# A change to a kernel

A Trainium2 kernel in Tile. Each change is traced through the code before it is run; then its result is given, and at the end why.

## The inputs

From the reference program:

~~~python
D_MODEL = 2048
BATCH = 1
SEQ = 1024
DEPTH = 2
D_MIX = D_MODEL
EPS = 1e-6
SWA_HEAD_DIM = 64
SWA_HEADS = D_MIX // 2 // SWA_HEAD_DIM
SWA_KV_HEADS = 4
SWA_GROUP = SWA_HEADS // SWA_KV_HEADS
SWA_WIDTH = SWA_HEADS * SWA_HEAD_DIM
SWA_KV_WIDTH = SWA_KV_HEADS * SWA_HEAD_DIM
WINDOW = 128
ROT_DIM = SWA_HEAD_DIM // 4
ROPE_THETA = 500000.0
SG_WIDTH = D_MIX // 4
SG_GROUPS = 8
SG_GROUP_DIM = SG_WIDTH // SG_GROUPS
SG_CHUNK = 128
GLA_HEADS = 4
GLA_WIDTH = D_MIX // 4
GLA_DV = GLA_WIDTH // GLA_HEADS
GLA_DK = GLA_DV // 2
GLA_KEY_WIDTH = GLA_HEADS * GLA_DK
GLA_GATE_RANK = 16
GLA_GATE_TAU = 16.0
GLA_CHUNK = 64
IN_SIZES = (SWA_WIDTH, SWA_KV_WIDTH, SWA_KV_WIDTH,
            SG_WIDTH, SG_WIDTH,
            GLA_KEY_WIDTH, GLA_KEY_WIDTH, GLA_WIDTH,
            GLA_GATE_RANK,
            D_MIX)
IN_PROJ_WIDTH = SWA_WIDTH + 2 * SWA_KV_WIDTH + 2 * SG_WIDTH + 2 * GLA_KEY_WIDTH + GLA_WIDTH + GLA_GATE_RANK + D_MIX
_drawn_inputs = setup_inputs
def setup_inputs(seed: int = 0) -> dict:
    key = jax.random.key(seed)
    ks = jax.random.split(key, 17)
    nrm = jax.random.normal
    f32 = jnp.float32
    x = nrm(ks[0], (BATCH, SEQ, D_MODEL), f32)
    c = nrm(ks[1], (BATCH, D_MODEL), f32)
    positions = jax.random.randint(ks[2], (BATCH, 1), 0, 4096, dtype=jnp.int32) + jnp.arange(SEQ, dtype=jnp.int32)[None, :]
    w_mod = nrm(ks[3], (DEPTH, D_MODEL, 3 * D_MODEL), f32) * (0.5 * D_MODEL ** -0.5)
    b_mod = 0.01 * nrm(ks[4], (DEPTH, 3 * D_MODEL), f32)
    g_pre = 1.0 + 0.05 * nrm(ks[5], (DEPTH, D_MODEL), f32)
    g_post = 1.0 + 0.05 * nrm(ks[6], (DEPTH, D_MODEL), f32)
    w_in = nrm(ks[7], (DEPTH, D_MODEL, IN_PROJ_WIDTH), f32) * (D_MODEL ** -0.5)
    w_out = nrm(ks[8], (DEPTH, D_MIX, D_MODEL), f32) * (D_MIX ** -0.5)
    swa_sinks = 0.5 * nrm(ks[9], (DEPTH, SWA_HEADS), f32)
    sg_w = nrm(ks[10], (DEPTH, SG_GROUPS, SG_CHUNK, SG_CHUNK), f32) * (SG_CHUNK ** -0.5)
    sg_b = 1.0 + 0.1 * nrm(ks[11], (DEPTH, SG_GROUPS, SG_CHUNK), f32)
    sg_ln_g = 1.0 + 0.05 * nrm(ks[12], (DEPTH, SG_WIDTH), f32)
    sg_ln_b = 0.02 * nrm(ks[13], (DEPTH, SG_WIDTH), f32)
    gla_w_gate_up = nrm(ks[14], (DEPTH, GLA_GATE_RANK, GLA_KEY_WIDTH), f32) * (GLA_GATE_RANK ** -0.5)
    gla_b_gate = 0.1 * nrm(ks[15], (DEPTH, GLA_KEY_WIDTH), f32)
    gla_norm_g = 1.0 + 0.05 * nrm(ks[16], (DEPTH, GLA_DV), f32)
    return {'x': x, 'c': c, 'positions': positions, 'w_mod': w_mod, 'b_mod': b_mod,
            'g_pre': g_pre, 'g_post': g_post, 'w_in': w_in, 'w_out': w_out, 'swa_sinks': swa_sinks,
            'sg_w': sg_w, 'sg_b': sg_b, 'sg_ln_g': sg_ln_g, 'sg_ln_b': sg_ln_b,
            'gla_w_gate_up': gla_w_gate_up, 'gla_b_gate': gla_b_gate, 'gla_norm_g': gla_norm_g}
def setup_inputs(seed=0):
    import zlib
    import numpy as np
    out = dict(_drawn_inputs(seed))
    spreads = {}
    factors = {'b_mod': 3.028,
     'g_post': 2.672,
     'swa_sinks': 8.0,
     'sg_b': 2.753,
     'sg_ln_g': 7.894,
     'sg_ln_b': 33.546,
     'gla_b_gate': 3.668,
     'gla_norm_g': 3.72}
    for name, (base, spread) in spreads.items():
        noise = np.random.default_rng([zlib.crc32(name.encode()), seed]).standard_normal(out[name].shape)
        drawn = base * np.exp(spread * noise) if base else spread * noise
        out[name] = __import__('jax').numpy.asarray(drawn.astype(out[name].dtype))
    for name, factor in factors.items():
        out[name] = (out[name] * factor).astype(out[name].dtype)
    return out
~~~

## The kernel

This version passes the check below. Parts that the changes do not touch are left out, as marked.

~~~python
from collections import deque
from contextlib import ExitStack
import concourse.bass as bass
import concourse.tile as tile
from concourse import mybir
from concourse.masks import make_identity
from concourse._compat import with_exitstack
F32 = mybir.dt.float32
F32R = mybir.dt.float32r
BF16 = mybir.dt.bfloat16
I32 = mybir.dt.int32
U8 = mybir.dt.uint8
AF = mybir.ActivationFunctionType
ALU = mybir.AluOpType
AX = mybir.AxisListType
PSUM = bass.MemoryType.PSUM
DRAM = bass.MemoryType.DRAM
P = 128
D = 2048
SEQ = 1024
DEPTH = 2
NH = 2
H = SEQ // NH
NT = H // P
NK = D // P
KC = 2
EPS = 1e-6
GROUPS = ("kcq", "q0", "cv", "q1", "zc", "sv", "su", "zb", "za0", "za1")
LAG = {"s": (3, 4), "e": 14, "t": (3, 5)}
GELU_C = 0.7978845608028654
CAP = -640.0
PRIO = 300
WM0 = 9
@with_exitstack
def hybrid_kernel(ctx: ExitStack, tc: tile.TileContext, a, y_out):
    nc = tc.nc
    const = ctx.enter_context(tc.tile_pool(name="const", bufs=1))
    dram = ctx.enter_context(tc.tile_pool(name="dram", bufs=1, space=DRAM))
    act_p = ctx.enter_context(tc.tile_pool(name="act", bufs=16))
    wraw_p = ctx.enter_context(tc.tile_pool(name="wraw", bufs=2))
    whl_p = ctx.enter_context(tc.tile_pool(name="whl", bufs=3))
    t2_p = ctx.enter_context(tc.tile_pool(name="t2", bufs=4))
    sm = ctx.enter_context(tc.tile_pool(name="sm", bufs=2))
    pj = ctx.enter_context(tc.tile_pool(name="pj", bufs=6, space=PSUM))
    mx = ctx.enter_context(tc.tile_pool(name="mx", bufs=2, space=PSUM))
    pools = {}
    V, S, G, PE = nc.vector, nc.scalar, nc.gpsimd, nc.tensor
    def load(out, in_):
        nc.sync.dma_start(out=out, in_=in_)
    def urgent():
        return tc.high_priority(offset=PRIO)
    clock = [0]
    lanes = {}
    def start(name, gen):
        lanes.setdefault(name, [deque(), None, 0])[0].append(gen)
    def step(lane):
        if lane[1] is None:
            if not lane[0]:
                return False
            lane[1] = lane[0].popleft()
        try:
            lane[2] = clock[0] + next(lane[1])
        except StopIteration:
            lane[1] = None
            lane[2] = clock[0]
        return True
    def tick():
        clock[0] += 1
        for lane in lanes.values():
            while (lane[1] is not None or lane[0]) and lane[2] <= clock[0]:
                step(lane)
    def drain(name, until=lambda: False):
        lane = lanes.get(name)
        while lane is not None and not until() and step(lane):
            pass
    def hold(shape=(P, 512), dt=F32):
        return pools["hold"].tile(list(shape), dt, tag="hold", name="hold")
    def t2(shape=(P, 512), dt=F32):
        return t2_p.tile(list(shape), dt, tag="t2", name="t2")
    def junk_tile():
        return sm.tile([P, 512], BF16, tag="junk", name="junk", bufs=1)
    def io_tile():
        return pools["q"].tile([P, 512], F32, tag="q", name="q")
    def mxt():
        return mx.tile([P, 512], F32, tag="mx", name="mx")
    def pjt():
        return pj.tile([P, 512], F32, tag="pj", name="pj")
    def col(n, name):
        return sm.tile([P, n], F32, tag=name, name=name)
    ident = const.tile([P, P], F32, name="ident")
    make_identity(nc, ident)
    ones = const.tile([P, P], F32, name="ones")
    V.memset(ones, 1.0)
    amask = const.tile([P, 2, P], F32, name="amask")
    pmask = const.tile([P, P], U8, name="pmask")
    gmask = const.tile([P, 3, P], U8, name="gmask")
    fcol = const.tile([P, 2], F32, name="fcol")
    load(fcol, a["k_fcol"])
    def rsqrt(out, src, n):
        i = sm.tile([P, n], I32, tag="rq_i", name="rq_i")
        V.tensor_scalar(i, src.bitcast(I32), 1, None, ALU.logical_shift_right)
        V.tensor_scalar(i, i, -1.0, 1597463007.0, ALU.mult, ALU.add)
        yv = i.bitcast(F32)
        for it in range(3):
            w = sm.tile([P, n], F32, tag="rq_w", name="rq_w")
            V.tensor_tensor(w, yv, yv, ALU.mult)
            V.scalar_tensor_tensor(w, w, -0.5, src, ALU.mult, ALU.mult)
            dst = out if it == 2 else sm.tile([P, n], F32, tag="rq_y", name="rq_y")
            V.scalar_tensor_tensor(dst, w, 1.5, yv, ALU.add, ALU.mult)
            yv = dst
    craw = const.tile([P, NK], F32, name="craw")
    load(craw, a["c"])
    sc = const.tile([P, NK], F32, name="sc")
    S.activation(sc, craw, AF.Tanh, scale=0.5)
    V.scalar_tensor_tensor(sc, sc, 1.0, craw, ALU.add, ALU.mult)
    V.tensor_scalar(sc, sc, 0.5, None, ALU.mult)
    cs_d = [[dram.tile([P, H], F32, name=f"cs{h}_{k}") for k in range(2)] for h in range(NH)]
# ... lines 118 to 149 left out
    acol = [const.tile([P, NK], F32, name=f"acol{l}") for l in range(DEPTH)]
    bcol = [const.tile([P, NK], F32, name=f"bcol{l}") for l in range(DEPTH)]
    mb = [const.tile([P, 2, NK], F32, name=f"mb{l}") for l in range(DEPTH)]
    gpc = [const.tile([P, NK], F32, name=f"gpc{l}") for l in range(DEPTH)]
    gate_d = [[dram.tile([P, 512], F32, name=f"gate{l}_{n}") for n in range(4)] for l in range(DEPTH)]
# ... lines 155 to 172 left out
    def mod_chunk(l, c):
        acc = pools["ma"].tile([P, 512], F32, tag="ma", name="ma")
        ws = []
        def fetch(k):
            w = pools["wm"].tile([P, 512], F32, tag="wm", name="wm")
            load(w, a["w_mod"][l, c, :, k])
            ws.append(w)
# ... lines 180 to 204 left out
    rstd = {}
    xsrc = {}
    x1_d = [[dram.tile([4, P, NT, P], F32, name=f"x1_{h}_{n}") for n in range(4)] for h in range(NH)]
    def x_tile(l, h, j):
        return a["x"][h, j] if l == 0 else x1_d[h][j // 4][j % 4]
    def x_row(l, h, n, t):
        src = a["x"][h, 4 * n:4 * n + 4] if l == 0 else x1_d[h][n]
        return src[:, :, t].rearrange("j p c -> p j c")
    def x_stats(h, tile_of):
        ss = sm.tile([P, NT, NK], F32, tag="xss", name="xss", bufs=1)
        for j in range(NK):
            xt = tile_of()
            load(xt, x_tile(0, h, j))
            for t in range(NT):
                junk = junk_tile()
                S.activation(junk[:, 0:P], xt[:, t], AF.Square, accum_out=ss[:, t, j:j + 1])
            yield 4
        finish_stats(0, h, ss)
    def finish_stats(l, h, ss):
        tot = col(NT, "xtot")
        V.tensor_reduce(tot, ss, AX.X, ALU.add)
        V.tensor_scalar(tot, tot, 1.0 / D, EPS, ALU.mult, ALU.add)
        r = const.tile([P, NT], F32, name=f"rstd{l}_{h}")
        rsqrt(r, tot, NT)
        rstd[l, h] = r
    def split(v):
        s = act_p.tile([P, 2, 512], F32R, tag="act", name="act")
        S.copy(s[:, 0], v)
        V.tensor_tensor(s[:, 1], v, s[:, 0].bitcast(F32), ALU.subtract)
        return s
    def h_scale(l, h, xt, eng=V):
        eng.tensor_tensor(xt, xt, rstd[l, h].unsqueeze(2).broadcast_to([P, NT, P]), ALU.mult)
    def h_fill(l, h, j, xt):
        pt = mxt()
        for t in range(NT):
            PE.transpose(pt[:, t * P:(t + 1) * P], xt[:, t], ident)
        v = t2()
        V.tensor_scalar(v, pt, acol[l][:, j:j + 1], bcol[l][:, j:j + 1], ALU.mult, ALU.add)
        return split(v)
    def h_filler(l, h, slots):
        xs = []
        def fetch():
            if len(xs) < NK:
                xt = io_tile().rearrange("p (t c) -> p t c", t=NT)
                load(xt, x_tile(l, h, len(xs)))
                xs.append(xt)
        for _ in range(3):
            fetch()
        h_scale(l, h, xs[0])
        def on_k(k):
            with urgent():
                fetch()
                if k + 1 < NK:
                    h_scale(l, h, xs[k + 1])
                slots.append(h_fill(l, h, k, xs[k]))
        return on_k
    wsrc = []
    wat = [0]
# ... lines 263 to 265 left out
    def w_load():
        if wat[0] < len(wsrc):
            src, cols = wsrc[wat[0]]
            wat[0] += 1
            if deep and wat[0] % 2:
                raw = pools["pt"].tile([P, KC, cols], F32, tag="PT", name="wraw2")
            else:
                raw = wraw_p.tile([P, KC, cols], F32, tag="wraw", name="wraw")
            load(raw, src)
            raws.append(raw)
    def w_split():
        if raws:
            raw = raws.popleft()
            hl = whl_p.tile([P, 2] + list(raw.shape[1:]), F32R, tag="whl", name="whl")
            S.copy(hl[:, 0], raw)
            V.tensor_tensor(hl[:, 1], raw, hl[:, 0].bitcast(F32), ALU.subtract)
            ready.append(hl)
            w_load()
    def w_take():
        with urgent():
            w_split()
        return ready.popleft()
    def mm_f(ps, hl, k2, m, slot, k):
        c = slice(m * P, (m + 1) * P)
        whi, wlo = hl[:, 0, k2, c], hl[:, 1, k2, c]
        PE.matmul(ps, lhsT=whi, rhs=slot[:, 0], start=(k == 0), stop=False)
        PE.matmul(ps, lhsT=whi, rhs=slot[:, 1], start=False, stop=False)
        PE.matmul(ps, lhsT=wlo, rhs=slot[:, 0], start=False, stop=(k == NK - 1))
    def mm_t(ps, hl, k2, t, slot, k):
        c = slice(t * P, (t + 1) * P)
        whi, wlo = hl[:, 0, k2], hl[:, 1, k2]
        PE.matmul(ps, lhsT=slot[:, 0, c], rhs=whi, start=(k == 0), stop=False)
        PE.matmul(ps, lhsT=slot[:, 0, c], rhs=wlo, start=False, stop=False)
        PE.matmul(ps, lhsT=slot[:, 1, c], rhs=whi, start=False, stop=(k == NK - 1))
    def group(mm, which, cols, slots, on_k=None):
        ps = [pjt()[:, 0:cols] for _ in which]
        for kc in range(NK // KC):
            hl = w_take()
            for k2 in range(KC):
                k = kc * KC + k2
                for m, w in enumerate(which):
                    mm(ps[m], hl, k2, w, slots[k], k)
                    tick()
                if on_k is not None:
                    on_k(k)
        return ps
    def proj_f(cols, slots, on_k=None):
        return group(mm_f, range(cols // P), 512, slots, on_k)
    def proj_t(cols, slots, on_k=None, toks=range(NT)):
        return group(mm_t, toks, cols, slots, on_k)
    swap = [i + 8 if i < 8 else i - 8 if i < 16 else i for i in range(32)]
    def att():
        return pools["at"].tile([P, 512], F32, tag="at", name="at")
    def rope(dst, raw, cst):
        sh = att()
        V.stream_shuffle(sh, raw, swap)
        V.tensor_tensor(dst, raw, cst[0], ALU.mult)
        V.tensor_tensor(sh, sh, cst[1], ALU.mult)
        V.tensor_tensor(dst, dst, sh, ALU.add)
    def silu2(dst, ps):
        t = t2()
        S.activation(t, ps, AF.Tanh, scale=0.5)
        V.scalar_tensor_tensor(dst, t, 1.0, ps, ALU.add, ALU.mult)
    def gelu2(dst, ps):
        x = t2()
        u = t2()
        with urgent():
            S.copy(x, ps)
        S.activation(u, x, AF.Square)
        V.tensor_scalar(u, u, 0.044715, 1.0, ALU.mult, ALU.add)
        V.tensor_tensor(u, u, x, ALU.mult)
        S.activation(u, u, AF.Tanh, scale=GELU_C)
        V.scalar_tensor_tensor(dst, u, 1.0, x, ALU.add, ALU.mult)
    y_d = [[dram.tile([P, 512], F32, name=f"y{h}_{j}") for j in range(NK)] for h in range(NH)]
    state = {}
    vprev = {}
    nsink, bgate, wup, sgb = [], [], [], []
    wup_t = const.tile([64, 256], F32, name="wup_t")
    def split_keys(j, kr, first):
        for p in range(2):
            g = 2 * j + p
            r, o = slice(64 * p, 64 * p + 64), slice(64 - 64 * p, 128 - 64 * p)
            if not first:
                V.tensor_copy(kh[g][:, 0:P], kh[g][:, H:H + P].bitcast(F32))
            S.copy(kh[g][r, P:], kr[r])
            S.copy(kh[g][o, P:], kr[r])
        if not first:
            V.tensor_copy(kl[j][:, 0:P], kl[j][:, H:H + P].bitcast(F32))
        for p in range(2):
            r = slice(64 * p, 64 * p + 64)
            V.tensor_tensor(kl[j][r, P:], kr[r], kh[2 * j + p][r, P:].bitcast(F32), ALU.subtract)
    def att_split(q):
        qs = pools["qs"].tile([P, 2, H], F32R, tag="qs", name="qs")
        for p in range(2):
            r, o = slice(64 * p, 64 * p + 64), slice(64 - 64 * p, 128 - 64 * p)
            S.copy(qs[r, p], q[r])
            V.tensor_tensor(qs[o, p], q[r], qs[r, p].bitcast(F32), ALU.subtract)
        return qs
    def attention(l, h, g0, qt, vt, cst):
        rope(qt[0], qt[0], cst)
        yield 5
        qs = att_split(qt[0])
        yield 6
        for m in range(4):
            i = 4 * g0 + m
            j = i // 4
            M = pools["m"].tile([P, 2, NT, P], F32, tag="M", name="M")
            for bp in range(2):
                sps = [mxt().rearrange("p (b k) -> p b k", b=2) for _ in range(2)]
                for b in range(2):
                    n = 2 * bp + b
                    k0 = P if h == 0 and n == 0 else 0
                    for p in range(2):
                        PE.matmul(sps[p][:, b, k0:], lhsT=qs[:, p, n * P:(n + 1) * P],
                                  rhs=kh[2 * j + p][:, n * P + k0:n * P + 256], start=True, stop=False)
                    for p in range(2):
# ... lines 382 to 420 left out
            for p in range(2):
                tp = mxt()
                for n in range(NT):
                    PE.transpose(tp[:, n * P:(n + 1) * P], M[:, p, n], ident)
                pt = pools["pt"].tile([P, 2, NT, P], F32, tag="PT", name="PT")
                V.tensor_tensor(pt, tp.rearrange("p (n q) -> p n q", n=NT).unsqueeze(1).broadcast_to([P, 2, NT, P]),
                                amask.unsqueeze(2).broadcast_to([P, 2, NT, P]), ALU.mult)
                pts.append(pt)
                yield LAG["t"][p]
            yp = mxt()
            for n in range(NT):
                prev = not (h == 0 and n == 0)
                for w in range(2 if prev else 1):
                    for p in range(2):
                        g = 2 * j + p
                        vv = vt[n + 1 - w]
                        PE.matmul(yp[64 * p:64 * p + 64, n * P:(n + 1) * P], lhsT=vv[:, g * 64:g * 64 + 64],
                                  rhs=pts[p][:, w, n], start=(w == 0), stop=(w == 1 or not prev))
            yt = att()
            S.activation(yt, yp, AF.Copy, scale=0.5)
            load(y_d[h][i], yt)
            yield 2
    def tok_to_y(h, ytok, base):
        for c in range(4):
            tp = mxt()
            for n in range(NT):
                PE.transpose(tp[:, n * P:(n + 1) * P], ytok[n][:, c * P:(c + 1) * P], ident)
            yt = att()
            S.copy(yt, tp)
            load(y_d[h][base + c], yt)
            yield 3
    def gates(l, cg):
        tp = mxt()
        for n in range(NT):
            PE.transpose(tp[0:16, n * P:(n + 1) * P], cg[n], ident)
        cgT = t2()[32 * l:32 * l + 16, :]
        S.copy(cgT, tp[0:16, :])
        yield 4
        bs = []
        for i in range(2):
            ps = mxt()
            PE.matmul(ps, lhsT=wup[l][:, i * P:(i + 1) * P], rhs=cgT, start=True, stop=True)
            mn = t2()
            V.tensor_scalar(mn, ps, bgate[l][:, i:i + 1], 0.0, ALU.add, ALU.min)
            ab = t2()
            S.activation(ab, ps, AF.Abs, bias=bgate[l][:, i:i + 1])
            S.activation(ab, ab, AF.Exp, scale=-1.0)
            S.activation(ab, ab, AF.Ln, bias=1.0)
            V.scalar_tensor_tensor(mn, mn, CAP, ab, ALU.max, ALU.subtract)
            b = hold()
            for n in range(NT):
                c = slice(n * P, (n + 1) * P)
                V.tensor_tensor_scan(b[:, c], ones, mn[:, c], 0.0, ALU.mult, ALU.add)
            bs.append(b)
            yield 4
        yield 8
        return bs
    def gla_scores(l, h, i, cq, ck, b):
        sts = []
        for p in range(2):
            st = hold((P, NT, P))
            G.memset(st, 0.0)
            sts.append(st)
        def level(hs):
            nb = 512 // (2 * hs)
            x = hold()
            bv = b.rearrange("p (n s) -> p n s", s=2 * hs)
            xv = x.rearrange("p (n s) -> p n s", s=2 * hs)
            V.tensor_tensor(xv, bv, bv[:, :, hs - 1:hs].broadcast_to([P, nb, 2 * hs]), ALU.subtract)
            S.activation(x, x, AF.Abs)
            S.activation(x, x, AF.Exp, scale=-1.0 / 16)
# ... lines 492 to 496 left out
        def put(p, ps, m):
            V.copy_predicated(sts[p], gmask[:, m].unsqueeze(1).broadcast_to([P, NT, P]),
                              ps.rearrange("p (n t) -> p n t", t=P))
        xs = []
        for hs in (64, 32, 16, 8):
            xs.append(level(hs))
            yield 4
        x64, x32, x16, x8 = xs
        yield 5
        for p in range(2):
            r = slice(64 * p, 64 * p + 64)
            ps = mxt()
            for n in range(NT):
                o = n * P
                PE.matmul(ps[:, o:o + P], lhsT=x8[r, o:o + P], rhs=x8[r, o:o + P], start=True, stop=True)
            for n in range(NT):
                for hs, x in ((16, x16), (32, x32), (64, x64)):
                    for e in range(0, P, 2 * hs):
                        o = n * P + e
                        PE.matmul(ps[e:e + hs, o + hs:o + 2 * hs], lhsT=x[r, o:o + hs], rhs=x[r, o + hs:o + 2 * hs],
                                  start=True, stop=True)
            put(p, ps, 0)
            yield 4
        x4 = level(4)
        yield 8
        for p in range(2):
            r = slice(64 * p, 64 * p + 64)
            ps = mxt()
            for n in range(NT):
                o = n * P
                PE.matmul(ps[:, o:o + P], lhsT=x4[r, o:o + P], rhs=x4[r, o:o + P], start=True, stop=True)
            put(p, ps, 1)
            yield 3
        dq = hold()
        bv = b.rearrange("p (n s) -> p n s", s=4)
        V.tensor_tensor(dq.rearrange("p (n s) -> p n s", s=4), bv, bv[:, :, 1:2].broadcast_to([P, P, 4]), ALU.subtract)
        kk = hold()
        S.activation(kk, dq, AF.Exp, scale=-1.0 / 16)
        S.activation(dq, dq, AF.Exp, scale=1.0 / 16)
        V.tensor_tensor(dq, dq, cq, ALU.mult)
        V.tensor_tensor(kk, kk, ck, ALU.mult)
        yield 8
        for p in range(2):
            r = slice(64 * p, 64 * p + 64)
            ps = mxt()
            for n in range(NT):
                o = n * P
                PE.matmul(ps[:, o:o + P], lhsT=kk[r, o:o + P], rhs=dq[r, o:o + P], start=True, stop=True)
            put(p, ps, 2)
            yield 3
        qd = hold()
        S.activation(qd, b, AF.Exp, scale=1.0 / 16)
        el = sm.tile([P, NT], F32, tag=f"el{i}", name=f"el{i}")
        V.tensor_copy(el.unsqueeze(2), qd.rearrange("p (n t) -> p n t", t=P)[:, :, P - 1:P])
        V.tensor_tensor(qd, qd, cq, ALU.mult)
        kd = t2()
        bv = b.rearrange("p (n t) -> p n t", t=P)
        V.tensor_tensor(kd.rearrange("p (n t) -> p n t", t=P), bv, bv[:, :, P - 1:P].broadcast_to([P, NT, P]), ALU.subtract)
        S.activation(kd, kd, AF.Exp, scale=-1.0 / 16)
        V.tensor_tensor(kd, kd, ck, ALU.mult)
        yield 8
        tp = mxt()
        for n in range(NT):
            PE.transpose(tp[:, n * P:(n + 1) * P], kd[:, n * P:(n + 1) * P], ident)
        kt = hold((P, NT, P))
        S.copy(kt.rearrange("p n t -> p (n t)"), tp)
        return sts, qd, el, kt
    def gla_blocks(l, h, res, cv):
        outs = []
        for n in range(NT):
            op = [mxt() for _ in range(2)]
            c = slice(n * P, (n + 1) * P)
            first = h == 0 and n == 0
            for i in range(2):
                for p in range(2):
                    hd = 2 * i + p
                    r = slice(64 * p, 64 * p + 64)
                    sts, qd, el, kt = res[i]
                    oc = op[p][:, i * P:(i + 1) * P]
# ... lines 576 to 584 left out
            if not (h == NH - 1 and n == NT - 1):
                sp = mxt()
                for i in range(2):
                    for p in range(2):
                        hd = 2 * i + p
                        PE.matmul(sp[64 * p:64 * p + 64, i * P:(i + 1) * P], lhsT=res[i][3][:, n, 64 * p:64 * p + 64],
                                  rhs=cv[n][:, hd * P:(hd + 1) * P], start=True, stop=True)
                st = sm.tile([P, 2, P], F32, tag="gstate", name="gstate")
                if first:
                    V.tensor_copy(st.rearrange("p a b -> p (a b)"), sp[:, 0:2 * P])
                else:
                    for i in range(2):
                        V.scalar_tensor_tensor(st[:, i], state[l][:, i], res[i][2][:, n:n + 1], sp[:, i * P:(i + 1) * P],
# ... lines 598 to 600 left out
        ss = sm.tile([P, NT, 4], F32, tag="gss", name="gss")
# ... lines 602 to 607 left out
        rs = sm.tile([P, NT, 4], F32, tag="grs", name="grs")
        rsqrt(rs.rearrange("p n h -> p (n h)"), ssf, 16)
        for n in range(NT):
            V.tensor_tensor(outs[n], outs[n], rs[:, n].unsqueeze(2).broadcast_to([P, 4, P]), ALU.mult)
            yield 1
        return outs
    def in_phase(l, h, slots, pre=None):
        cst = []
        for k in range(2):
            t = pools["cs"].tile([P, H], F32, tag=f"cs{k}", name=f"cs{k}")
            load(t, cs_d[h][k])
            cst.append(t)
        def evac(n, tile_of, ps, scale=1.0):
            out = []
            with urgent():
                for m in range(n):
                    t = tile_of()
                    if scale == 1.0:
                        S.copy(t, ps[m])
                    else:
                        S.activation(t, ps[m], AF.Copy, scale=scale)
                    out.append(t)
            return out
        def keys(kraw):
            for j in range(2):
                rope(kraw[j], kraw[j], cst)
                yield 5
                split_keys(j, kraw[j], h == 0)
                yield 5
        ps = pre or proj_f(512, slots)
        kraw = evac(2, t2, ps)
        cq = evac(2, hold, ps[2:], 0.125)
        start("att", keys(kraw))
        ps = ps[4:] + proj_f(P, slots) if pre else proj_f(256, slots)
        ck = evac(2, hold, ps)
        ps = proj_t(272, slots)
        vt = evac(4, lambda: pools["v"].tile([P, 272], F32, tag="v", name="v"), ps)
        vt = [vprev.get(l)] + vt
# ... lines 646 to 648 left out
        def gla_a():
            b = yield from gates(l, [t[:, 256:272] for t in vt[1:]])
            for i in range(2):
                res.append((yield from gla_scores(l, h, i, cq[i], ck[i], b[i])))
        def gla_b(cv):
            outs.extend((yield from gla_blocks(l, h, res, cv)))
        start("gla", gla_a())
        qt = evac(4, io_tile, proj_f(512, slots))
        start("att", attention(l, h, 0, qt, vt, cst))
        cv = evac(4, hold, proj_t(512, slots))
        start("gla", gla_b(cv))
        ps = proj_f(512, slots)
        drain("att", until=lambda: lanes["att"][1] is None)
        qt = evac(4, io_tile, ps)
        start("att", attention(l, h, 1, qt, vt, cst))
        ps = proj_t(512, slots)
        zt = []
        for n in range(NT):
            t = hold()
            with urgent():
                silu2(t, ps[n])
            zt.append(t)
        def gla_c():
            gn = t2()
            load(gn.rearrange("p (h d) -> p h d", h=4), a["gla_norm_g"][l:l + 1].unsqueeze(1).broadcast_to([P, 4, P]))
            for n in range(NT):
                V.scalar_tensor_tensor(zt[n], zt[n], 0.5, gn, ALU.mult, ALU.mult)
                of = outs[n].rearrange("p h d -> p (h d)")
                V.tensor_tensor(of, of, zt[n], ALU.mult)
                yield 2
            yield from tok_to_y(h, [o.rearrange("p h d -> p (h d)") for o in outs], 12)
        start("gla", gla_c())
        ps = proj_t(512, slots)
        vn = []
        for n in range(NT):
            vn.append(hold())
            gelu2(vn[n], ps[n])
        def norm():
            mv = sm.tile([P, NT, 2], F32, tag="ln_mv", name="ln_mv")
            for n in range(NT):
                st = col(6, "ln_st")
                V.bn_stats(st, vn[n])
                V.bn_aggr(mv[:, n], st)
                yield 1
            var = col(NT, "ln_var")
            V.tensor_scalar(var.unsqueeze(2), mv[:, :, 1:2], 4.0 * EPS, None, ALU.add)
            rs = col(NT, "ln_rs")
            rsqrt(rs, var, NT)
            lng = hold()
            load(lng, a["sg_ln_g"][l:l + 1].broadcast_to([P, 512]))
            lnb = hold()
            load(lnb, a["sg_ln_b"][l:l + 1].broadcast_to([P, 512]))
            for n in range(NT):
                V.tensor_scalar(vn[n], vn[n], mv[:, n, 0:1], rs[:, n:n + 1], ALU.subtract, ALU.mult)
                V.tensor_tensor(vn[n], vn[n], lng, ALU.mult)
                V.tensor_tensor(vn[n], vn[n], lnb, ALU.add)
                yield 2
        start("sg", norm())
        ps = proj_t(512, slots)
        uz = []
        for n in range(NT):
            t = hold()
            gelu2(t, ps[n])
            uz.append(t)
        ps = proj_t(512, slots)
        for n in range(NT):
            t = t2()
            with urgent():
                silu2(t, ps[n])
            V.scalar_tensor_tensor(uz[n], uz[n], 0.25, t, ALU.mult, ALU.mult)
        def mix():
            sgw = []
            for k in range(2):
                t = hold((P, 4, P))
                load(t, a["sg_w"][l, :, 4 * k:4 * k + 4])
                G.affine_select(t, t, pattern=[[0, 4], [1, P]], compare_op=ALU.is_ge, fill=0.0, base=0,
                                channel_multiplier=-1)
                sgw.append(t)
            yield 8
            for n in range(NT):
                ps_ = mxt()
                for g in range(8):
                    PE.matmul(ps_[:, g * 64:(g + 1) * 64], lhsT=sgw[g // 4][:, g % 4], rhs=vn[n][:, g * 64:(g + 1) * 64],
                              start=True, stop=True)
                pv = ps_.rearrange("p (g c) -> p g c", c=64)
                V.tensor_tensor(vn[n].rearrange("p (g c) -> p g c", c=64), pv,
                                sgb[l].unsqueeze(2).broadcast_to([P, 8, 64]), ALU.add)
                V.tensor_tensor(vn[n], vn[n], uz[n], ALU.mult)
                yield 3
            yield from tok_to_y(h, vn, 8)
        start("sg", mix())
        def za(ps, g):
            out = []
            with urgent():
                for m in range(4):
                    s = hold()
                    silu2(s, ps[m])
                    yt = io_tile()
                    load(yt, y_d[h][4 * g + m])
                    V.tensor_tensor(s, s, yt, ALU.mult)
                    out.append(s)
            return out
        ps = proj_f(512, slots)
        s0 = za(ps, 0)
        ys = []
        yts = []
        drain("gla")
        drain("sg")
        def fetch():
            if len(yts) < 8:
                yt = io_tile()
                load(yt, y_d[h][8 + len(yts)])
                yts.append(yt)
        def on_k(k):
            with urgent():
                if k >= 1:
                    fetch()
                if k < 4:
                    ys.append(split(s0[k]))
                elif k < 12:
                    ys.append(split(yts[k - 4]))
        ps = proj_f(512, slots, on_k)
        drain("att")
        with urgent():
            ys.extend(split(s) for s in za(ps, 1))
        return ys
    def out_phase(l, h, ys, fill, cuts=(tuple(range(NT)),)):
        og = {}
        xr = {}
        ss = sm.tile([P, NT, 4], F32, tag="oss", name="oss")
        def finals(toks):
            nt = len(toks)
            tot = col(nt, "xtot")
            V.tensor_reduce(tot, ss[:, toks[0]:toks[0] + nt], AX.X, ALU.add)
            V.tensor_scalar(tot, tot, 1.0 / D, EPS, ALU.mult, ALU.add)
            ro = col(nt, "ro")
            rsqrt(ro, tot, nt)
            sx = sm.tile([P, NT, 4], F32, tag="xss4", name="xss4")
            todo = [(t, n) for n in range(4) for t in toks]
            def fetch(t, n):
                if (t, n) not in xr:
                    xr[t, n] = t2()
                    load(xr[t, n].rearrange("p (j c) -> p j c", j=4), x_row(l, h, n, t))
            for i, (t, n) in enumerate(todo):
                for nxt in todo[i:i + 2]:
                    fetch(*nxt)
                o = og[t, n]
                m = toks.index(t)
                V.scalar_tensor_tensor(o, o, ro[:, m:m + 1], xr[t, n], ALU.mult, ALU.add)
                if l == DEPTH - 1:
                    r0 = h * H + t * P
                    load(y_out[0, r0:r0 + P, n * 512:(n + 1) * 512], o)
                else:
                    S.activation(junk_tile(), o, AF.Square, accum_out=sx[:, t, n:n + 1])
                    load(x_row(l + 1, h, n, t), o.rearrange("p (j c) -> p j c", j=4))
                yield 3
            if l < DEPTH - 1:
                finish_stats(l + 1, h, sx)
        for n in range(4):
            gt = pools["gp"].tile([P, 512], F32, tag="gp", name="gp")
            drain("mod", until=lambda: (l, 8 + n) in done)
            load(gt, gate_d[l][n])
            for toks in cuts if n == 3 else (tuple(range(NT)),):
                if n == 3 and len(cuts) > 1 and toks == cuts[-1]:
                    spare = [io_tile() for _ in range(4)] + [k[:, 0:512].bitcast(F32) for k in kh]
                    for n2 in range(4):
                        for t in toks:
                            xr[t, n2] = spare.pop(0)
                            load(xr[t, n2].rearrange("p (j c) -> p j c", j=4), x_row(l, h, n2, t))
                ps = proj_t(512, ys, fill() if n == 3 and fill else None, toks)
                with urgent():
                    for m, t in enumerate(toks):
                        S.activation(junk_tile(), ps[m], AF.Square, accum_out=ss[:, t, n:n + 1])
                        o = hold()
                        V.tensor_tensor(o, ps[m], gt, ALU.mult)
                        og[t, n] = o
                if n == 3:
                    start("fin", finals(toks))
    phases = [(l, h) for l in range(DEPTH) for h in range(NH)]
    for l, h in phases:
        G_ = [(a["w_in"][l, k], 512) for k in range(len(GROUPS))]
# ... lines 830 to 837 left out
    slots = []
    with tc.tile_pool(name="start", bufs=1) as st:
        scb = st.tile([P, NK, 32], F32, name="scb")
        V.tensor_copy(scb, sc.unsqueeze(2).broadcast_to([P, NK, 32]))
        xg = [st.tile([P, 4, NT, P], F32, name=f"x0_{g}") for g in range(4)]
        ss0 = sm.tile([P, NT, 4], F32, tag="xss4", name="xss4")
# ... lines 844 to 847 left out
        def first_load(c):
            if c < 8:
                k = slice(c * KC, (c + 1) * KC)
                pool, tag = (st, "raw_a") if c % 3 == 2 else (wraw_p, "wraw")
                r = pool.tile([P, KC, 512], F32, tag=tag, name="raw_a")
                load(r, a["w_in"][0, 0, :, k])
                raw_a.append(r)
                r = st.tile([P, KC, P], F32, name="raw_b", bufs=3)
                load(r, a["w_ck"][0, :, k, 0:P])
                raw_b.append(r)
        def first_split(c):
            if c < 8:
                for raw, hls, cols in ((raw_a, hl_a, 512), (raw_b, hl_b, P)):
                    r = raw.popleft()
                    if cols == P:
                        hl = st.tile([P, 2, KC, P], F32R, name="hl_b", bufs=2)
                    else:
                        hl = whl_p.tile([P, 2, KC, 512], F32R, tag="whl", name="whl")
                    S.copy(hl[:, 0], r)
                    V.tensor_tensor(hl[:, 1], r, hl[:, 0].bitcast(F32), ALU.subtract)
                    hls.append(hl)
        def mod_load(i):
            if i < 64:
                w = st.tile([P, 2, 512], F32, name="wm0", bufs=WM0)
                load(w, a["w_mod"][0, i // 8, :, 2 * (i % 8):2 * (i % 8) + 2])
                ws.append(w)
# ... lines 874 to 877 left out
        for _ in rope_tables(0):
# ... lines 879 to 903 left out
        def tail(c, acc):
            mod_columns(0, c, acc, 4)
            yield
            pts = []
            for j in (2 * c, 2 * c + 1):
                pt = mxt()
                for t in range(NT):
                    PE.transpose(pt[:, t * P:(t + 1) * P], xg[j // 4][:, j % 4, t], ident)
                v = t2()
                V.tensor_scalar(v, pt, acol[0][:, j:j + 1], bcol[0][:, j:j + 1], ALU.mult, ALU.add)
                slots.append(split(v))
                yield
        todo = work()
        rest = iter(())
        at = [0]
        def go(n=1):
            for _ in range(n):
                if at[0] // 5 < min(len(slots), NK):
                    at[0] += 1
                    next(todo)
        first_split(0)
        for c in range(8):
            for q in range(8):
# ... lines 927 to 936 left out
                if q >= 1:
                    next(rest, None)
                go()
            acc = st.tile([P, 512], F32, name="mod_acc", bufs=2)
            with urgent():
                S.copy(acc, mps)
            go(2)
            rest = tail(c, acc)
# ... lines 945 to 947 left out
        for _ in todo:
            pass
    load(mb[1], a["b_mod_col"][1])
    load(gpc[1], a["g_pre"][1])
    load(amask, a["k_amask"])
    pm32 = t2((P, P), I32)
    load(pm32, a["k_pmask"])
    V.tensor_copy(pmask, pm32)
    gm32 = t2((P, 3, P), I32)
    load(gm32, a["k_gmask"])
    V.tensor_copy(gmask, gm32)
    for l in range(DEPTH):
        s_ = const.tile([P, 16], F32, name=f"nsink{l}")
        load(s_, a["swa_sinks"][l:l + 1].broadcast_to([P, 16]))
        V.tensor_scalar(s_, s_, -1.0, None, ALU.mult)
        nsink.append(s_)
        b_ = const.tile([P, 2], F32, name=f"bgate{l}")
        load(b_, a["gla_b_gate"][l])
        bgate.append(b_)
        w_ = wup_t[32 * l:32 * l + 16, :]
        load(w_, a["gla_w_gate_up"][l])
        wup.append(w_)
        b2_ = const.tile([P, 8], F32, name=f"sgb{l}")
        load(b2_, a["sg_b"][l])
        sgb.append(b2_)
    for name, bufs in (("hold", 16), ("gp", 1), ("cs", 1), ("v", 6), ("q", 4), ("qs", 1), ("m", 1), ("pt", 2), ("wm", 2), ("at", 2),
                       ("ma", 1), ("kk", 1)):
        pools[name] = ctx.enter_context(tc.tile_pool(name=name, bufs=bufs))
    kh = [pools["kk"].tile([P, P + H], F32R, name=f"kh{g}") for g in range(4)]
    kl = [pools["kk"].tile([P, P + H], F32R, name=f"kl{j}") for j in range(2)]
    start("mod", iter((60,)))
    for n in range(4):
        start("mod", mod_chunk(0, 8 + n))
    start("mod", rope_tables(1))
    start("mod", x_stats(1, lambda: pools["wm"].tile([P, NT, P], F32, tag="wm", name="wm")))
# ... lines 983 to 985 left out
    for k, (l, h) in enumerate(phases):
        ys = in_phase(l, h, slots, pre)
        pre = None
        slots = []
        def fill(k=k, slots=slots):
            l2, h2 = phases[k + 1]
            if l2 != l:
                drain("mod")
            drain("mod", until=lambda: (l2, h2) in rstd)
            drain("fin")
            return h_filler(l2, h2, slots)
        if k + 1 < len(phases):
            out_phase(l, h, ys, fill)
        else:
            deep.append(True)
            w_load()
            w_load()
            out_phase(l, h, ys, None, ((0, 1), (2, 3)))
    drain("fin")
_INS = ["x", "c", "positions", "w_mod", "b_mod", "b_mod_col", "g_pre", "g_post", "w_in", "w_vcg", "w_ck",
        "w_out", "swa_sinks", "sg_w", "sg_b", "sg_ln_g", "sg_ln_b", "gla_w_gate_up", "gla_b_gate", "gla_norm_g",
        "k_amask", "k_pmask", "k_gmask", "k_fcol"]
def layout(i):
    import numpy as np
    L = DEPTH
    heads = []
    for t in range(8):
        j, r = divmod(t, 4)
        heads += [(2 * j) * 4 + r, (2 * j + 1) * 4 + r]
    qc = np.concatenate([np.arange(h * 64, h * 64 + 64) for h in heads])
    w = i["w_in"]
    def ktiles(cols):
        m = w[:, :, cols]
        return m.reshape(L, 16, P, -1).transpose(0, 2, 1, 3)
    r = np.arange
    cols = {
        "kcq": np.concatenate([r(1024, 1280), r(2560, 2816)]),
        "q0": qc[:512], "q1": qc[512:],
        "sv": r(2048, 2560), "su": r(1536, 2048), "zb": r(4624, 5136),
        "cv": r(3072, 3584), "zc": r(5136, 5648),
        "za0": 3600 + qc[:512], "za1": 3600 + qc[512:],
    }
    o = {}
    o["w_in"] = np.stack([ktiles(cols[g]) for g in GROUPS], axis=1)
    o["w_vcg"] = ktiles(np.concatenate([r(1280, 1536), r(3584, 3600)]))
    o["w_ck"] = ktiles(r(2816, 3072))
    rows = np.concatenate([qc[:512], r(1024, 2048), qc[512:]])
    o["w_out"] = i["w_out"][:, rows].reshape(L, 16, P, 4, 512).transpose(0, 3, 2, 1, 4)
    o["x"] = i["x"].reshape(NH, NT, P, 16, P).transpose(0, 3, 2, 1, 4)
    o["c"] = i["c"].reshape(16, P).T
    o["positions"] = i["positions"]
    wm = i["w_mod"].reshape(L, 16, P, 3 * D)
    shift, scale, gate = (wm[..., k * D:(k + 1) * D] for k in range(3))
    ss = np.stack([shift.reshape(L, 16, P, 8, 2, P), scale.reshape(L, 16, P, 8, 2, P)], axis=5)
    chunks = np.concatenate([ss.reshape(L, 16, P, 8, 512), gate.reshape(L, 16, P, 4, 512)], axis=3)
    o["w_mod"] = chunks.transpose(0, 3, 2, 1, 4)
    o["b_mod"] = i["b_mod"]
    o["b_mod_col"] = i["b_mod"].reshape(L, 3, 16, P)[:, 0:2].transpose(0, 3, 1, 2)
    o["g_pre"] = i["g_pre"].reshape(L, 16, P).transpose(0, 2, 1)
    o["g_post"] = i["g_post"]
    o["swa_sinks"] = i["swa_sinks"][:, heads]
    o["sg_w"] = i["sg_w"].transpose(0, 3, 1, 2)
    o["sg_b"] = i["sg_b"].transpose(0, 2, 1)
    o["sg_ln_g"] = i["sg_ln_g"]
    o["sg_ln_b"] = i["sg_ln_b"]
    o["gla_w_gate_up"] = i["gla_w_gate_up"]
    o["gla_b_gate"] = i["gla_b_gate"].reshape(L, 2, P).transpose(0, 2, 1)
    o["gla_norm_g"] = i["gla_norm_g"]
    k, q = np.meshgrid(r(P), r(P), indexing="ij")
    o["k_amask"] = np.stack([k <= q, k > q], axis=1).astype(np.float32)
    o["k_pmask"] = (q <= k).astype(np.int32)
    def lev(hs):
        return (k // (2 * hs) == q // (2 * hs)) & (k % (2 * hs) < hs) & (q % (2 * hs) >= hs)
    o["k_gmask"] = np.stack([lev(64) | lev(32) | lev(16) | lev(8), lev(4), (k // 4 == q // 4) & (k <= q)],
                            axis=1).astype(np.int32)
    d = r(P) % 64
    freq = np.where(d < 16, 500000.0 ** (-(d % 8) * 0.125), 0.0)
    sign = np.where(d < 8, -1.0, np.where(d < 16, 1.0, 0.0))
    o["k_fcol"] = np.stack([freq, sign], axis=1).astype(np.float32)
    return o
def kernel(**inputs):
    import numpy as _np
    import concourse.bacc as _bacc
    import concourse.tile as _tile
    from concourse import mybir as _mybir
    from concourse.bass_utils import run_bass_kernel_spmd as _run
    laid = layout({k: _np.asarray(v) for k, v in inputs.items()})
    nc = _bacc.Bacc("TRN2", target_bir_lowering=False, num_devices=1)
    arrays, args = {}, {}
    for name in _INS:
        a = _np.ascontiguousarray(laid[name])
        arrays[f"in_{name}_dram"] = a
        args[name] = nc.dram_tensor(f"in_{name}_dram", a.shape, _mybir.dt.from_np(a.dtype), kind="ExternalInput").ap()
    out = nc.dram_tensor("out_0_dram", (1, SEQ, D), _mybir.dt.float32, kind="ExternalOutput").ap()
    with _tile.TileContext(nc) as tc:
        hybrid_kernel(tc, args, out)
    r = _run(nc, [arrays], core_ids=[0])
    return r.results[0]["out_0_dram"]
~~~

## The check

Each version is built for the chip and then run in the instruction-level simulator with its race detector on. The run must end, and the outputs must be finite and agree with the reference within bounds. A version can fail by a data race, a semaphore race, a deadlock, NaN or inf, wrong values, a read of memory that it has not written, or a refusal by the build. The simulator fills memory that was never written with NaN and refuses most reads of bytes that still belong to an earlier tile. Tile gives a tile its slot at its first write; tiles of one tag take their slots in the order in which the code first writes them, while other ready work may be reordered; a deadlock over slots is found when the kernel is built. The race detector takes semaphore waits and drains, with what follows from them, as order. Queue order serves between TensorE's matmuls and transposes, except in the row-tile case below; on another engine it does not order a compute instruction's write after an earlier compute instruction's read, whatever the distance. It also counts as data races, when nothing orders them, two engines on one PSUM bank and 32-partition quadrant, reads included; two matmuls from different row tiles of one tiling mode into one bank and quadrant; and two Pool instructions in which different Q7 cores both read or both write the same 16 partitions, the cores being counted from each operand's start partition. A wait on an engine's compute instruction covers its earlier compute instructions. Most reads of SBUF or PSUM bytes last written under another tensor's name are refused, padding included.

## Change 1, to the kernel above

~~~diff
--- before.py
+++ after.py
@@ -679,9 +679,9 @@
             yield from tok_to_y(h, [o.rearrange("p h d -> p (h d)") for o in outs], 12)
         start("gla", gla_c())
         ps = proj_t(512, slots)
-        vn = []
+        va = pools["vn"].tile([P, NT, 512], F32, tag="vn", name="vn")
+        vn = [va[:, n] for n in range(NT)]
         for n in range(NT):
-            vn.append(hold())
             gelu2(vn[n], ps[n])
         def norm():
             mv = sm.tile([P, NT, 2], F32, tag="ln_mv", name="ln_mv")
@@ -725,16 +725,19 @@
                                 channel_multiplier=-1)
                 sgw.append(t)
             yield 8
+            for g in range(0, 8, 2):
+                ps_ = mxt()
+                c = slice(g * 64, g * 64 + P)
+                for k in range(2):
+                    PE.matmul(ps_[:, k * 256:(k + 1) * 256], lhsT=sgw[g // 4][:, g % 4 + k],
+                              rhs=va[:, :, (g + k) * 64:(g + k + 1) * 64], start=True, stop=True)
+                V.tensor_tensor(va[:, :, c].rearrange("p n (g c) -> p g n c", g=2),
+                                ps_.rearrange("p (g n c) -> p g n c", g=2, n=NT),
+                                sgb[l][:, g:g + 2].unsqueeze(2).unsqueeze(3).broadcast_to([P, 2, NT, 64]), ALU.add)
+                yield 3
             for n in range(NT):
-                ps_ = mxt()
-                for g in range(8):
-                    PE.matmul(ps_[:, g * 64:(g + 1) * 64], lhsT=sgw[g // 4][:, g % 4], rhs=vn[n][:, g * 64:(g + 1) * 64],
-                              start=True, stop=True)
-                pv = ps_.rearrange("p (g c) -> p g c", c=64)
-                V.tensor_tensor(vn[n].rearrange("p (g c) -> p g c", c=64), pv,
-                                sgb[l].unsqueeze(2).broadcast_to([P, 8, 64]), ALU.add)
                 V.tensor_tensor(vn[n], vn[n], uz[n], ALU.mult)
-                yield 3
+            yield 3
             yield from tok_to_y(h, vn, 8)
         start("sg", mix())
         def za(ps, g):
@@ -970,7 +973,7 @@
         b2_ = const.tile([P, 8], F32, name=f"sgb{l}")
         load(b2_, a["sg_b"][l])
         sgb.append(b2_)
-    for name, bufs in (("hold", 16), ("gp", 1), ("cs", 1), ("v", 6), ("q", 4), ("qs", 1), ("m", 1), ("pt", 2), ("wm", 2), ("at", 2),
+    for name, bufs in (("hold", 12), ("vn", 1), ("gp", 1), ("cs", 1), ("v", 6), ("q", 4), ("qs", 1), ("m", 1), ("pt", 2), ("wm", 2), ("at", 2),
                        ("ma", 1), ("kk", 1)):
         pools[name] = ctx.enter_context(tc.tile_pool(name=name, bufs=bufs))
     kh = [pools["kk"].tile([P, P + H], F32R, name=f"kh{g}") for g in range(4)]
~~~

### Trace

1. The hunks in order.
 - `in_phase`, `su`-side evacuation: `vn` stops being four `hold()` tiles and becomes four slices `va[:, n]` of one `[P, NT, 512]` F32 tile, in a new pool and tag `vn`.
 - `mix`: the token-block loop of eight 64-column matmuls becomes four trips over group pairs. Each takes one `mxt()` bank, two matmuls of 256 columns with `rhs=va[:, :, (g + k) * 64:...]`, and one V add with bias `sgb[l][:, g:g+2]`. The multiply by `uz[n]` moves to a later loop without its own yields.
 - Pool list: `hold` goes from 16 to 12 buffers, and `("vn", 1)` is added.

2. Space. Four `hold` slots of 512 F32 are 4 × 2048 = 8192 bytes per partition. `va` is 4 × 512 × 4 = 8192 bytes. The total does not grow.

3. Are the new operands legal? For g=0: k=0 writes `ps_[:, 0:256]` with `sgw[0][:, 0]` and `va[:, :, 0:64]`; k=1 writes `ps_[:, 256:512]` with `sgw[0][:, 1]` and `va[:, :, 64:128]`. For g=4: `sgw[1][:, 0]` and `[:, 1]`. For g=6: `sgw[1][:, 2]` and `[:, 3]`, columns 384:448 and 448:512. The moving operand is P × 4 × 64 = 256 columns, and the output of 256 F32 lies inside one 2 KiB bank. The V add has one PSUM input, an output `[P, 2, 4, 64]`, a PSUM view `p g n c` in the same order, and a bias broadcast to the same shape. VectorE takes one PSUM tensor here, which the Trainium skill allows. No refusal is seen.

4. Does `start=True` for k=1 harm k=0 in the same bank? The Trainium skill's PSUM page says the flag clears has-written bits over the bank but not data. The k=0 half is a complete single matmul with nothing more to accumulate, so its data stays.

5. Does the in-place update corrupt a later pair? Trip g reads columns g*64 to g*64+127 of all four token blocks and writes the same columns after its matmuls. Trip g+2 reads other columns. The multiply by `uz[n]` reads all columns after all four trips, by code order and tracked dependencies. The value is the same mixing plus bias plus gate as before. This closes.

6. Who writes `va` before it is read? `gelu2(vn[n], ps[n])` ends in `V.scalar_tensor_tensor(dst, u, 1.0, x, ...)` over 512 columns for n = 0..3, which fills the tile. `norm` and `mix` come later in the `sg` lane. The next phase's `va` needs the one slot back, and the release follows `tok_to_y`'s transposes; `drain("sg")` issues these before the phase ends. This closes too.

7. What does 12 `hold` slots do in places where `vn` is not live? Start with `out_phase`: `o = hold()` is made 16 times in `og`, four per n. Trip n=3 needs slots 13 to 16. Do they wait on themselves? `finals` needs `ss`, written by `S.activation(junk_tile(), ps[m], AF.Square, accum_out=...)`, which reads PSUM and needs no `hold`. `todo` is n-major, so `finals` first consumes `og[0..3, 0]`, already written, and its stores free slots. Other ready work may pass the waiting multiply. So this place alone is slower, without a cycle shown.

8. Next, the GLA lane. In code order the first `hold` tiles of a phase are `cq = evac(2, hold, ...)` and `ck = evac(2, hold, ps)`: 4. `gates` makes `b = hold()` twice: 6. `gla_scores` for i=0 makes `sts`, two tiles first written by `G.memset(st, 0.0)`: 8. Then `for hs in (64, 32, 16, 8): xs.append(level(hs))`, each with `x = hold()`: 12. This fits exactly. After the two `put(p, ps, 0)` trips the four x tiles go free; `x4`, `dq`, `kk`, `qd`, `kt` follow, with at most 8 + 3 or so alive.

9. At the end of i=0, `return sts, qd, el, kt` keeps two `sts`, `qd` and `kt`: 4 `hold` tiles (`el` is from `sm`). `cq[0]`, `ck[0]` and `b[0]` are past their last reads and go free. Still alive are `cq[1]`, `ck[1]`, `b[1]`: 3. Total 7.

10. Trip i=1: `sts` adds 2, total 9. `level(64)` 10, `level(32)` 11, `level(16)` 12. `level(8)` wants a thirteenth slot for its first write, `V.tensor_tensor(xv, bv, ...)`. With 16 buffers there was room: 13 of 16. With 12 there is none, so something live must be freed first.

11. Could one of the twelve be freed without x8?
 - x64, x32, x16: their readers are the matmuls `for hs, x in ((16, x16), (32, x32), (64, x64))`, which write into `ps` regions that `PE.matmul(ps[:, o:o + P], lhsT=x8[r, ...], ...)` writes first. The write-after-write order puts x8's matmul ahead, for p=0 and p=1. These wait on x8.
 - `sts` of i=1: `put` writes it from that same `ps`, and it is returned afterwards. It waits on x8.
 - `b[1]`, `cq[1]`, `ck[1]`: read after the levels by `dq`, `kk`, `qd` and `kd`. `dq = hold()`, `kk` and `qd` are first written after x8 under the tag's order. They wait on x8.
 - `sts`, `qd`, `kt` of i=0: their readers are in `gla_blocks`, over `res[i]`. `kt` is read as `res[i][3][:, n, ...]` for every n.

12. Could `gla_blocks` release the i=0 tiles early by reordering? `kt` of i=0 is read for n = 0..3, into an `sp` bank that also takes the i=1 matmuls from `res[1][3]`, written after x8. `mx` has 2 banks, each shared by i=0 and i=1 products, so the banks fill with work awaiting i=1 before n=3. Moreover the `sp` matmul reads `cv[n]`, and `cv = evac(4, hold, ...)` comes at about tick 128 of the lane, whereas x8 of i=1 comes near tick 100 (20 for gates, about 65 for i=0, then 12). So `cv` is first written after x8 in tag order and cannot get a slot before it. The i=0 `kt` cannot be freed. The same holds for the whole phase: every route out leads back to x8's slot.

13. The middle of `level` (lines 492 to 496) is left out. The printed code shows `x = hold()`, two exponent steps on `x` in place, and the caller using the returned value as the matmul operand `x8[r, ...]`. The count assumes that the returned operand is that `x` tile. The `gla_blocks` lines left out can only add readers of `res`, not take these away.

14. Other places, briefly. `va` itself is not part of the cycle, since it is first written much later. No new semaphore or cross-engine PSUM access is seen: `ps_` is written by PE and read by V under tracked dependencies.

15. Weighing. The mixing rewrite traces as correct in values, space and operands. The fault is the smaller `hold` tag: its 16 buffers were shared over time, and `gla_scores` at i=1 needs 13 while `vn` does not yet exist. The wait for the thirteenth slot is circular in the first phase, on every schedule that keeps the tag's first-write order. The forecast is a slot deadlock found when the kernel is built.

Verdict before the run: it deadlocks (chance of passing: 4 in 100).

### Result

The version deadlocked.

~~~text
DeadlockException: Deadlock detected!
Tile t2_3575 (needed by I-3576, InstDMACopy from kernel.py::49) is waiting for a slot of tag 't2' (without tag= or offset=, a tile's tag is its name) of pool 't2' (bufs=4); all of that tag's slots are held by t2_2776, t2_2824, t2_2827, t2_3572.
Tile M_2718 (needed by I-2729, InstMemset from kernel.py::388) is waiting for a slot of tag 'M' (without tag= or offset=, a tile's tag is its name) of pool 'm' (bufs=1); all of that tag's slots are held by M_2384.
Tile hold_2315 (needed by I-2316, InstTensorTensor from kernel.py::489) is waiting for a slot of tag 'hold' (without tag= or offset=, a tile's tag is its name) of pool 'hold' (bufs=12); all of that tag's slots are held by hold_1214, hold_1329, hold_1667, hold_1722, hold_1724, hold_2140, hold_2222, hold_2224, hold_2226, hold_2228, hold_2256, hold_2282.
Tile qs_2580 (needed by I-2581, InstTensorCopy from kernel.py::361) is waiting for a slot of tag 'qs' (without tag= or offset=, a tile's tag is its name) of pool 'qs' (bufs=1); all of that tag's slots are held by qs_2271.
Tile wm_2896 (needed by I-2897, InstDMACopy from kernel.py::49) is waiting for a slot of tag 'wm' (without tag= or offset=, a tile's tag is its name) of pool 'wm' (bufs=2); all of that tag's slots are held by wm_2843, wm_2845.
Tile ma_2842 (needed by I-2847, InstTensorScalarPtr from kernel.py::185) is waiting for a slot of tag 'ma' (without tag= or offset=, a tile's tag is its name) of pool 'ma' (bufs=1); all of that tag's slots are held by ma_2053.
Tile whl_2701 (needed by I-2702, InstTensorCopy from kernel.py::280) is waiting for a slot of tag 'whl' (without tag= or offset=, a tile's tag is its name) of pool 'whl' (bufs=3); all of that tag's slots are held by whl_2501, whl_2563, whl_2634.
[cut]
~~~

## Trying a fix

Step 10 found this fault: `hold_2315` (I-2316, the subtract at line 489 in `level`) is x8 of i=1, and twelve tiles, `hold_1214` to `hold_2282`, hold all 12 slots. A repair needs slots without growing SBUF; `vn` stands empty then. The message is cut.

~~~diff
--- before.py
+++ after.py
@@ -482,7 +482,6 @@
             G.memset(st, 0.0)
             sts.append(st)
-        def level(hs):
+        def level(hs, x):
             nb = 512 // (2 * hs)
-            x = hold()
             bv = b.rearrange("p (n s) -> p n s", s=2 * hs)
             xv = x.rearrange("p (n s) -> p n s", s=2 * hs)
@@ -499,6 +498,7 @@
                               ps.rearrange("p (n t) -> p n t", t=P))
         xs = []
-        for hs in (64, 32, 16, 8):
-            xs.append(level(hs))
+        xa = pools["vn"].tile([P, NT, 512], F32, tag="vn", name="vn")
+        for w, hs in enumerate((64, 32, 16, 8)):
+            xs.append(level(hs, xa[:, w]))
             yield 4
         x64, x32, x16, x8 = xs
@@ -518,5 +518,5 @@
             put(p, ps, 0)
             yield 4
-        x4 = level(4)
+        x4 = level(4, hold())
         yield 8
         for p in range(2):
@@ -656,5 +656,8 @@
         qt = evac(4, io_tile, proj_f(512, slots))
         start("att", attention(l, h, 0, qt, vt, cst))
-        cv = evac(4, hold, proj_t(512, slots))
+        ps = proj_t(512, slots)
+        ca = pools["vn"].tile([P, NT, 512], F32, tag="vn", name="vn")
+        parts = iter([ca[:, n] for n in range(NT)])
+        cv = evac(4, lambda: next(parts), ps)
         start("gla", gla_b(cv))
         ps = proj_f(512, slots)
~~~

The four levels and `cv` now take turns in the `vn` slot before `va`, so i=1 needs at most 11 `hold` slots, and moving `cv` avoids 15. Space is unchanged. `gla_blocks` likely reaches exactly 12: eight result tiles and four outputs. The risks are that count, a left-out use of `hold`, and the sixteen `og` tiles, whose first ones `finals` should free. Chance of passing: 74 in 100.

The patched version passed the check.

The run confirms that twelve `hold` slots suffice once the four levels and `cv` leave that tag, and that the patched program fits and gives right values; it was not run on a chip. The patch cures the fault and keeps the whole change. It gives up overlap: levels, `cv` and `va` take turns in one slot. That `gla_blocks` peaks at exactly 12 was a guess at left-out lines, which the pass does not prove.

## Why change 1 failed

The rule is that slots of a tag are given in first-write order, and a first write with no free slot waits for a release. It deadlocks when every release waits in turn on that first write. It comes from the check's text; the count comes from the code. Before the change, 16 buffers protected these lines: thirteen live tiles fitted. The four slots given to `vn` were not all spare at `gla_scores`: the thirteenth tile needed one of them.

On a chip. The build stops while the instructions are being ordered, so no program exists and nothing reaches a chip.

The trace in hindsight. The forecast was right. Step 10 decided it: "`level(8)` wants a thirteenth slot". Step 12's ticks also hold: 20 + 65 + 12 = 97 for `x8`, against 128 for `cv`.

Two slips, both harmless. The first is step 1's "`su`-side evacuation". In `GROUPS` the order is `"zc", "sv", "su"`, and `vn` follows `zt`, so it belongs to `sv`; `uz` is `su`. The second is step 13's "two exponent steps on `x`": the printed lines are one `AF.Abs` and one `AF.Exp`. Both work in place on `x`, so the count is the same.

Step 12's claim that the two `mx` banks fill before n=3 rests partly on the left-out lines of `gla_blocks`, and step 13 rests on those of `level`. The result settles that the slots do not come free.

The first run stopped in the build, so it did not test the new mixing. The patched version keeps it and passed, which bears out steps 2 to 6. It also bears out step 7's finding of no cycle in `out_phase`, since `hold` still has 12 slots there.

To carry over. When a change cuts the `bufs` of a shared tag, even by no more than the tiles it moves out, count at every other place that uses the tag the tiles that cannot be freed before the next first write, above all where the moved tiles do not yet exist.
